# A change to a kernel

A Trainium2 kernel in Tile. Each change is traced through the code before it is run; then its result is given, and at the end why.

## The inputs

From the reference program:

~~~python
D_MODEL = 1024
BATCH = 1
SEQ = 512
DEPTH = 1
CHUNK = 64
D_MIX = D_MODEL
ATTN_HEADS = 8
ATTN_KV_HEADS = 2
HEAD_DIM = 64
ATTN_GROUP = ATTN_HEADS // ATTN_KV_HEADS
WINDOW = 128
WIN_CHUNKS = WINDOW // CHUNK
BAND = (WIN_CHUNKS + 1) * CHUNK
D_ATTN = ATTN_HEADS * HEAD_DIM
D_KV = ATTN_KV_HEADS * HEAD_DIM
POOL_WINDOWS = (2, 4, 8, 16)
POOL_GROUPS = len(POOL_WINDOWS)
D_POOL = D_MIX - D_ATTN
POOL_GROUP_DIM = D_POOL // POOL_GROUPS
D_IN = D_ATTN + 2 * D_KV + D_POOL
REL_BUCKETS = 32
REL_MAX_DIST = 128
PEER_KEYS = 128
PEER_EXPERTS = PEER_KEYS * PEER_KEYS
PEER_HEADS = 8
PEER_TOPK = 16
PEER_QDIM = 256
PEER_HALF = PEER_QDIM // 2
PEER_TOKEN_BLOCK = 128
EPS = 1e-6
NEG_INF = -1e30
DEPTH_2 = 2
GRID_W = 64
CTX_LEN = 256
N_MIXERS = 4
NORM_EPS = 1e-6
ROPE_THETA = 10000.0
BLOCK = 128
NEG_INF_2 = -1e30
DIFF_HEADS = D_MODEL // (2 * HEAD_DIM)
DIFF_V_DIM = 2 * HEAD_DIM
DIFF_QK_WIDTH = 2 * DIFF_HEADS * HEAD_DIM
DIFF_V_WIDTH = DIFF_HEADS * DIFF_V_DIM
def setup_inputs(seed=0):
    out = dict(first_inputs(seed))
    for name, value in second_inputs(seed + 1).items():
        if name != "x":
            out[name + "_2"] = value
    return out
def setup_inputs(seed=0):
    import zlib
    import numpy as np
    out = dict(_drawn_inputs(seed))
    spreads = {}
    factors = {'norm1_g': 4.196,
     'q_norm_g': 8.0,
     'k_norm_g': 8.0,
     'attn_sinks': 8.0,
     'pool_scale': 4.859,
     'norm2_g': 49.881,
     'norm2_2': 10.149,
     'diff_q_norm_2': 8.0,
     'diff_k_norm_2': 8.0,
     'diff_lam_q1_2': 64.0,
     'diff_lam_k1_2': 64.0,
     'diff_lam_q2_2': 200.0,
     'diff_lam_k2_2': 8.0,
     'diff_subln_2': 40.296,
     'rel_bias': 3.129,
     'sc_w_in_2': 3.597,
     'sc_conv_w_2': 3.606,
     'sc_w_out_2': 3.606}
    for name, (base, spread) in spreads.items():
        noise = np.random.default_rng([zlib.crc32(name.encode()), seed]).standard_normal(out[name].shape)
        drawn = base * np.exp(spread * noise) if base else spread * noise
        out[name] = jnp.asarray(drawn.astype(out[name].dtype))
    for name, factor in factors.items():
        out[name] = (out[name] * factor).astype(out[name].dtype)
    return out
~~~

## The kernel

This version passes the check below. Parts that the changes do not touch are left out, as marked.

~~~python
import math
from contextlib import ExitStack, contextmanager
from functools import partial
import numpy as np
import concourse.bass as bass
import concourse.tile as tile
from concourse import mybir
from concourse._compat import with_exitstack
from concourse.masks import make_identity
F32 = mybir.dt.float32
F32R = mybir.dt.float32r
F16 = mybir.dt.float16
U32 = mybir.dt.uint32
I32 = mybir.dt.int32
AF = mybir.ActivationFunctionType
ALU = mybir.AluOpType
AX = mybir.AxisListType
PSUM = bass.MemoryType.PSUM
DRAM = bass.MemoryType.DRAM
P = 128
D = 1024
KT = 8
T = 512
NT = 4
CTX = 256
EPS = 1e-6
NEG = -1e30
LAM_INIT = 0.8 - 0.6 * math.exp(-0.3 * 0)
SQRT_MAX = 1.8446742e19
FF = 2816
FKT = FF // P
TB = 16
NG = 64
HALVES = ((0, 256), (256, T))
ND = T - NG
NB = ND // TB
NACT = 10
NSP = 48
NPRE = 18
NDUR = 26
NMS = 2
NPH = 8
PMB = 4
CROWS = [(0, 1, 16), (1, 2, 8), (2, 3, 5), (3, 4, 4), (4, 5, 3), (5, 8, 2), (8, 16, 1)]
COFF = [0, 16, 24, 29, 33, 36, 38, 40] + list(range(42, 50))
NCAND = 50
GS = 16384.0
VEC = {}
def _vec_layout():
    at = 0
    for name, n in (
        ("norm1_g", 8), ("norm2_g", 8), ("n1_0", 8), ("n1_1", 8), ("n2_0", 8), ("n2_1", 8),
        ("ada_b", 96), ("pool_scale", 4), ("qn", 1), ("kn", 1), ("dqn", 1), ("dkn", 1),
        ("subln", 1), ("conv", 24),
    ):
        VEC[name] = (at, n)
        at += n
    return at
NVEC = _vec_layout()
@with_exitstack
def decoder_kernel(ctx: ExitStack, tc: tile.TileContext, I, out):
    nc = tc.nc
    V, A, G, PE = nc.vector, nc.scalar, nc.gpsimd, nc.tensor
    const = ctx.enter_context(tc.tile_pool(name="const", bufs=1))
    res = ctx.enter_context(tc.tile_pool(name="res", bufs=1))
    wp = ctx.enter_context(tc.tile_pool(name="wp", bufs=4))
    scr = ctx.enter_context(tc.tile_pool(name="scr", bufs=4))
    sm = ctx.enter_context(tc.tile_pool(name="sm", bufs=4))
    mmp = ctx.enter_context(tc.tile_pool(name="mmp", bufs=2, space=PSUM))
    aux = [None, 0]
    drp = ctx.enter_context(tc.tile_pool(name="drp", bufs=1, space=DRAM))
    ident = const.tile([P, P], F32, name="ident")
    make_identity(nc, ident)
    ones = const.tile([P, P], F32, name="ones")
    V.memset(ones, 1.0)
    ident16 = const.tile([P, P], F16, name="ident16")
    V.tensor_copy(ident16, ident)
    mhalf = const.tile([P, 8], F32, name="mhalf")
    V.memset(mhalf, -0.5)
    vec = const.tile([P, NVEC], F32, name="vec")
    nc.sync.dma_start(vec, I["vec"])
    sel = const.tile([P, 8, 16], F32, name="sel")
    nc.gpsimd.dma_start(sel, I["sel"])
    def vc(name, j=0):
        return vec[:, VEC[name][0] + j:VEC[name][0] + j + 1]
    x = res.tile([P, KT, T], F32, name="x")
    for j in range(KT):
        nc.sync.dma_start(x[:, j], I["x"][:, j])
    hi = res.tile([P, KT, T], F32R, name="hi")
    lo = res.tile([P, KT, T], F32R, name="lo")
    acc = res.tile([P, T], F32, name="acc")
    turn = [0]
    def mm_tile(name="mm"):
        turn[0] += 1
        if aux[0] is not None and turn[0] % (aux[1] // 2 + 1):
            return aux[0].tile([P, T], F32, tag="ax", name=name)
        return mmp.tile([P, T], F32, tag="mm", name=name)
    ax_tile = mm_tile
    @contextmanager
    def aux_pool(name, bufs=6):
        with tc.tile_pool(name=name, bufs=bufs, space=PSUM) as p:
            aux[:] = p, bufs
            yield
            aux[0] = None
    def after(inst, first):
        if first is not None:
            tc.add_manual_dep(inst.ins, first.ins.name, mybir.DependencyInfo(
                mybir.DependencyClass.NoSync, mybir.DependencyReason.DATA), reason="pace")
    pe_gate = [None]
    def load_w(src, n=8, pool_lo=False, pool=wp):
        raw = wp.tile([P, 8, P], F32, tag="raw", name="raw", bufs=3)
        wh = pool.tile([P, 8, P], F32R, tag="wh", name="wh", bufs=4)
        wl = pool.tile([P, 8, P], F32R, tag="wl", name="wl", bufs=4)
        nc.sync.dma_start(raw[:, :n], src)
        A.activation(wh[:, :n], raw[:, :n], AF.Copy)
        (G if pool_lo else V).tensor_tensor(wl[:, :n], raw[:, :n], wh[:, :n].bitcast(F32), ALU.subtract)
        return wh, wl
    def mm3(ps, w, xh, xl, n=8, n0=0, start=True, stop=True):
        wh, wl = w
        for i in range(n):
            s = start and i == 0
            PE.matmul(ps, wh[:, i], xh(i), start=s, stop=False)
            PE.matmul(ps, wh[:, i], xl(i), start=False, stop=False)
            PE.matmul(ps, wl[:, i], xh(i), start=False, stop=stop and i == n - 1)
    def part3(ps, w, xh, xl, i, c0, c1, first, last):
        wh, wl = w
        mm = PE.matmul(ps, wh[:, i], xh(i)[:, c0:c1], start=first, stop=False)
        if first:
            after(mm, pe_gate[0])
        PE.matmul(ps, wh[:, i], xl(i)[:, c0:c1], start=False, stop=False)
        PE.matmul(ps, wl[:, i], xh(i)[:, c0:c1], start=False, stop=last)
    def linear(srcs, evac, xh=None, xl=None, N=T, n=8, pool_lo=False, head=None, tail=None, between=None):
        xh = xh or (lambda i: hi[:, i])
        xl = xl or (lambda i: lo[:, i])
        order = list(range(n))
        j0, j1 = 0, len(srcs)
        if head:
            j0 = 4
            ws = [load_w(src, n, pool_lo) for src in srcs[:4]]
            for c0, c1 in head:
                pss = [mm_tile()[:, :c1 - c0] for _ in ws]
                for i in order:
                    for w, ps in zip(ws, pss):
                        part3(ps, w, xh, xl, i, c0, c1, i == order[0], i == order[-1])
                    if between:
                        between()
                for j, ps in enumerate(pss):
                    evac(j, ps, c0, c1)
        if tail:
            j1 -= 4
        for j in range(j0, j1):
            w = load_w(srcs[j], n, pool_lo)
            ps = mm_tile()[:, :N]
            for i in order:
                part3(ps, w, xh, xl, i, 0, N, i == order[0], i == order[-1])
            evac(j, ps, 0, N)
        if tail:
            ranges, then, *pool = tail
            ws = [load_w(src, n, pool_lo, *pool) for src in srcs[j1:]]
            for c0, c1 in ranges:
                for j, w in enumerate(ws):
                    ps = mm_tile()[:, :c1 - c0]
                    for i in order:
                        part3(ps, w, xh, xl, i, c0, c1, i == order[0], i == order[-1])
                    evac(j1 + j, ps, c0, c1)
                then(c0, c1)
    def split(h, l, src, scale=None):
        if scale is None:
            A.activation(h, src, AF.Copy)
            return V.tensor_tensor(l, src, h.bitcast(F32), ALU.subtract)
        else:
            A.activation(h, src, AF.Copy, scale=scale)
            return V.scalar_tensor_tensor(l, src, scale, h.bitcast(F32), ALU.mult, ALU.subtract)
    def ss_add(xt, j, c0, c1, a):
        if j == 0:
            A.activation(a[:, c0:c1], xt[:, j, c0:c1], AF.Square)
        else:
            sq = scr.tile([P, T], F32, tag="s2k", name="sq")
            A.activation(sq[:, :c1 - c0], xt[:, j, c0:c1], AF.Square)
            V.tensor_tensor(a[:, c0:c1], a[:, c0:c1], sq[:, :c1 - c0], ALU.add)
    def rpow(dst, src_ap, n, scale, shape=None):
        t = sm.tile([P, 8], F32, tag="rp", name="rp")
        tv = t[:, :n] if shape is None else t[:, :n].rearrange("p (a b) -> p a b", a=shape[0])
        V.tensor_scalar(tv, src_ap, scale, EPS, ALU.mult, ALU.add)
        G.tensor_tensor(dst, t[:, :n], mhalf[:, :n], ALU.pow)
    def head_rstd(dst, rows, nt):
        rw = scr.tile([P, T], F32, tag="s2k", name="rw")
        A.activation(rw[:16, :nt * P], rows[:16, :nt * P], AF.Copy)
        pt = ax_tile("pt")
        for t in range(nt):
            PE.transpose(pt[:, t * 16:(t + 1) * 16], rw[:16, t * P:(t + 1) * P], ident[:16, :16])
        n = nt * 16
        d = dst.rearrange("p a b -> p (a b)")
        m = sm.tile([P, 64], F32, tag="hm", name="hm", bufs=2)
        y = sm.tile([P, 64], F32, tag="hy", name="hy", bufs=2)
        V.tensor_scalar(m[:, :n], pt[:, :n], 1.0 / 64, EPS, ALU.mult, ALU.add)
        A.activation(y[:, :n], m[:, :n], AF.Sqrt)
        V.reciprocal(y[:, :n], y[:, :n])
        V.tensor_tensor(d, y[:, :n], y[:, :n], ALU.mult)
        V.scalar_tensor_tensor(d, d, -0.5, m[:, :n], ALU.mult, ALU.mult)
        V.scalar_tensor_tensor(d, d, 1.5, y[:, :n], ALU.add, ALU.mult)
    def head_rows(dst, r, nt):
        pt = ax_tile("pt")
        for t in range(nt):
            PE.transpose(pt[:16, t * P:(t + 1) * P], r[:, t], ident)
        A.activation(dst[:16, :nt * P], pt[:16, :nt * P], AF.Copy)
    def add_sq(rows, src, j, first, last, c0=0, c1=T):
        sq = scr.tile([P, T], F32, tag="s2k", name="sq")
        A.activation(sq[:, :c1 - c0], src, AF.Square)
        PE.matmul(rows[:16, c0:c1], sel[:, j], sq[:, :c1 - c0], start=first, stop=last)
    def rstd_bc(a, c0, c1):
        n, nt = c1 - c0, (c1 - c0) // P
        ps = mm_tile("ssp")
        for t in range(nt):
            PE.matmul(ps[:, t * P:(t + 1) * P], a[:, c0 + t * P:c0 + (t + 1) * P], ones, start=True, stop=True)
        r = sm.tile([P, 4], F32, tag="r4", name="r4")
        rpow(r[:, :nt], ps[:, :n].rearrange("p (t n) -> p t n", n=P)[:, :, 0], nt, 1.0 / D)
        pb = mm_tile("rbc")
        for t in range(nt):
            PE.matmul(pb[:, t * P:(t + 1) * P], r[:, t:t + 1].to_broadcast([P, P]), ident, start=True, stop=True)
        return pb[:, :n]
    def norm_apply(xt, c0, c1, a, acol, shcol, oh, ol):
        pb = rstd_bc(a, c0, c1)
        for k in range(KT):
            a0 = scr.tile([P, T], F32, tag="s2k", name="a0")[:, :c1 - c0]
            h, l = oh[:, k, c0:c1], ol[:, k, c0:c1]
            V.scalar_tensor_tensor(a0, xt[:, k, c0:c1], acol(k), pb, ALU.mult, ALU.mult)
            if shcol is None:
                split(h, l, a0)
            else:
                A.activation(h, a0, AF.Identity, bias=shcol(k))
                V.scalar_tensor_tensor(l, a0, shcol(k), h.bitcast(F32), ALU.add, ALU.subtract)
    def normer(acol, shcol=None):
        return lambda c0, c1: norm_apply(x, c0, c1, acc, acol, shcol, hi, lo)
    def add_res(gcol=None, ss=True):
        def ev(j, ps, c0, c1):
            if gcol is None:
                V.tensor_tensor(x[:, j, c0:c1], x[:, j, c0:c1], ps, ALU.add)
            else:
                V.scalar_tensor_tensor(x[:, j, c0:c1], ps, gcol(j), x[:, j, c0:c1], ALU.mult, ALU.add)
            if ss:
                ss_add(x, j, c0, c1, acc)
        return ev
    for j in range(KT):
        split(hi[:, j], lo[:, j], x[:, j], vc("norm1_g", j))
        ss_add(x, j, 0, T, acc)
    mod = res.tile([P, 2, 48], F32, name="mod")
    cmod = res.tile([P, 16], F32, name="cmod")
    acols = res.tile([P, 5, 8], F32, name="acols")
    with tc.tile_pool(name="mix", bufs=1) as mx:
        bias = mx.tile([P, 8, 256], F32, name="bias")
        nc.gpsimd.dma_start(bias, I["bias"])
        sink = mx.tile([P, 8], F32, name="sink")
        nc.gpsimd.dma_start(sink, I["sinks"].to_broadcast([P, 8]))
        rcnt = mx.tile([P, 4, 16], F32, name="rcnt")
        nc.gpsimd.dma_start(rcnt, I["rcnt"])
        poolw = mx.tile([P, 4, P], F32, name="poolw")
        nc.gpsimd.dma_start(poolw, I["pool_w"])
        q1 = mx.tile([P, 4, T], F32, name="q1")
        k1 = mx.tile([P, T], F32, name="k1")
        vT = mx.tile([P, T], F32, name="vT")
        pch = mx.tile([P, 4, T], F32, name="pch")
        vpad = mx.tile([P, NT, 2, P], F32, name="vpad")
        ah = mx.tile([P, 4, T], F32R, name="ah")
        al = mx.tile([P, 4, T], F32R, name="al")
        V.memset(vpad, 0.0)
        auxs = aux_pool("ax1")
        auxs.__enter__()
        rb = mx.tile([P, T], F32, name="rb")
        A.activation(rb, rstd_bc(acc, 0, T), AF.Copy)
        rows1 = ax_tile("rows1")
        def ev_in(j, ps, c0=0, c1=T):
            if j < 5:
                dst = q1[:, j] if j < 4 else k1
                V.tensor_tensor(dst, ps, rb, ALU.mult)
                add_sq(rows1, dst, j, j == 0, j == 4)
            elif j == 5:
                V.tensor_tensor(vT, ps, rb, ALU.mult)
                pv = ax_tile("pv")
                for t in range(NT):
                    PE.transpose(pv[:, t * P:(t + 1) * P], vT[:, t * P:(t + 1) * P], ident)
                pvv = pv.rearrange("p (t n) -> p t n", n=P)
                V.tensor_copy(vpad[:, :, 0, 0:64], pvv[:, :, 0:64])
                V.tensor_copy(vpad[:, :, 1, 64:128], pvv[:, :, 64:128])
            else:
                V.tensor_tensor(pch[:, j - 6], ps, rb, ALU.mult)
        linear([I["w_in"][j] for j in range(6)], ev_in, head=[(0, T)])
        selT = mx.tile([16, P], F32, name="selT")
        nc.gpsimd.dma_start(selT, I["selT"][:, 4])
        rqk = mx.tile([P, NT, 16], F32, name="rqk")
        head_rstd(rqk, rows1, NT)
        rq8 = mx.tile([P, NT, 8], F32, name="rq8")
        V.tensor_scalar(rq8, rqk[:, :, 0:8], 0.125, None, ALU.mult)
        gqk = mx.tile([P, 1], F32, name="gqk")
        V.tensor_tensor(gqk, vc("qn"), vc("kn"), ALU.mult)
        krow = mx.tile([16, T], F32, name="krow")
        head_rows(krow, rqk, NT)
        kb = ax_tile("kb")
        PE.matmul(kb, selT, krow, start=True, stop=True)
        V.scalar_tensor_tensor(k1, k1, gqk, kb, ALU.mult, ALU.mult)
        auxs.__exit__(None, None, None)
        s2c = tc.tile_pool(name="s2a", bufs=2, space=PSUM)
# ... lines 303 to 305 left out
        for t in range(NT):
            k0 = max(t - 1, 0) * P
            nk = (t + 1) * P - k0
            sb = mx.tile([P, 8, 256], F32, tag="sb", name="sb", bufs=2)
            for ip in range(2):
                ps = s2p.tile([P, 2, 2, 256], F32, tag="s2", name="s")
                for i2 in range(2):
                    for hf in range(2):
                        pr = slice(hf * 64, hf * 64 + 64)
                        PE.matmul(ps[:, hf, i2, :nk], q1[pr, 2 * ip + i2, t * P:(t + 1) * P], k1[pr, k0:k0 + nk],
                                  start=True, stop=True)
                for i2 in range(2):
# ... lines 318 to 321 left out
            m = sm.tile([P, 8], F32, tag="m8", name="m8")
            V.tensor_reduce(m, sb[:, :, :nk], AX.X, ALU.max)
            V.tensor_tensor(m, m, sink, ALU.max)
            es = sm.tile([P, 8], F32, tag="es", name="es")
            V.tensor_tensor(es, sink, m, ALU.subtract)
            V.tensor_scalar(m, m, -1.0, None, ALU.mult)
            den = sm.tile([P, 8], F32, tag="den", name="den")
# ... lines 329 to 337 left out
            for s, (hf, kj) in enumerate(steps):
# ... lines 339 to 341 left out
                pT = scr.tile([P, T], F32, tag="s2k", name="pT")
# ... lines 343 to 354 left out
        for g in range(4):
            cur = pch[:, g]
            for lv in range(g + 1):
                sh = 1 << lv
                nxt = mx.tile([P, T], F32, tag="pw", name="pw", bufs=2)
# ... lines 360 to 362 left out
            d = mx.tile([P, T], F32, tag="pd", name="pd", bufs=2)
# ... lines 364 to 372 left out
        auxs.__exit__(None, None, None)
    def col(t2, j):
        return t2[:, j:j + 1]
    def mod_tile(l, j, pool, cs, junk, tag):
        aw = pool.tile([P, D], F32, tag=tag, name="aw", bufs=3)
        nc.gpsimd.dma_start(aw, I["ada_w"][l, j])
        inst = V.tensor_tensor_reduce(junk, aw, cs[:, 0], 1.0, 0.0, ALU.mult, ALU.add, mod[:, l, j:j + 1])
        if l == 0 and j < 16:
            V.tensor_tensor_reduce(junk, aw, cs[:, 1], 1.0, 0.0, ALU.mult, ALU.add, cmod[:, j:j + 1])
        return inst
    def mods_done(l, j0, j1, gains=()):
        at = VEC["ada_b"][0] + 48 * l
        V.tensor_tensor(mod[:, l, j0:j1], mod[:, l, j0:j1], vec[:, at + j0:at + j1], ALU.add)
        for n, src, g in gains:
            V.scalar_tensor_tensor(acols[:, n], src, 1.0, vec[:, VEC[g][0]:VEC[g][0] + 8], ALU.add, ALU.mult)
    @contextmanager
    def mod_work(pool, tiles):
        cs = pool.tile([P, 1, D], F32, name="csw")
        nc.gpsimd.dma_start(cs[:, 0], I["c"].to_broadcast([P, D]))
        A.activation(cs, cs, AF.Silu)
        junk = pool.tile([P, D], F16, name="junk")
        todo = list(tiles)
        def step(k, first=None):
            while todo and k > 0:
                t = todo.pop(0)
                if callable(t):
                    t()
                else:
                    after(mod_tile(*t, pool, cs, junk, "aw"), first)
                    k -= 1
            while todo and callable(todo[0]):
                todo.pop(0)()
        yield step
        step(len(todo))
    gdr = drp.tile([NB, P, P, TB], F32, name="gdr")
    adr = drp.tile([NSP, P, ND], F32, name="adr") if NSP else None
    exc = tc.tile_pool(name="ex", bufs=1)
    ex = exc.__enter__()
    if NG:
        h2n = ex.tile([P, D], F32, name="h2n")
        idx = ex.tile([P, NG], I32, name="idx")
        gwt = ex.tile([P, NG], F32, name="gwt")
        dot = ex.tile([P, NG], F32, name="dot")
        gacc = ex.tile([P, D], F32, name="gacc")
        gjk = ex.tile([P, D], F16, name="gjk")
        fold = ex.tile([P, NG], F32, name="fold")
        nc.gpsimd.dma_start(fold, I["fold"])
    xhd = lambda i: hi[:, i, :ND]
    xld = lambda i: lo[:, i, :ND]
    def expert_up(c0, c1, pool_lo=False, spill=False):
        acts = []
        def ev_u(c, ps, *_):
            at = ex.tile([P, ND], F32, tag="act", name="act", bufs=NACT)
            A.activation(at, ps, AF.Gelu)
            if spill:
                nc.scalar.dma_start(adr[c0 + c], at)
            acts.append(at)
        linear([I["peer_u"][c] for c in range(c0, c1)], ev_u, xhd, xld, ND, pool_lo=pool_lo)
        return acts
    rtc = tc.tile_pool(name="rt", bufs=1)
    rt = rtc.__enter__()
    e1T = rt.tile([P, T], F16, name="e1T")
    e2T = rt.tile([P, T], F16, name="e2T")
    ghi = rt.tile([P, T], F16, name="ghi")
    glo = rt.tile([P, T], F16, name="glo")
    with aux_pool("axr"):
        if NG:
            for q in range(2):
                pn = ax_tile("pn")
                for u in range(4):
                    k = 4 * q + u
                    tmp = scr.tile([P, T], F32, tag="s2k", name="tmp")
                    tm = tmp[:, :P].rearrange("p (r t) -> p r t", t=NG)
                    V.tensor_tensor(tm, hi[:, k, ND:].bitcast(F32).unsqueeze(1).to_broadcast([P, P // NG, NG]),
                                    lo[:, k, ND:].bitcast(F32).unsqueeze(1).to_broadcast([P, P // NG, NG]), ALU.add)
                    PE.transpose(pn[:, u * P:(u + 1) * P], tmp[:, :P], ident)
                A.activation(h2n[:, q * T:(q + 1) * T], pn, AF.Copy)
        with tc.tile_pool(name="rs", bufs=1) as rs:
            skT = rs.tile([P, 16, P], F32, name="skT")
            nc.gpsimd.dma_start(skT, I["subkeys"])
            tv = rs.tile([P, NT, 16, 16], F32, name="tv")
            tiu = rs.tile([P, NT, 16, 16], U32, name="tiu")
            def top16(vals, pos, src, w):
                rep = rs.tile([P, P], F32, tag="rep", name="rep", bufs=3)
                V.max(vals[:, 0:8], src)
                V.max_index(pos[:, 0:8], vals[:, 0:8], src)
                V.match_replace(rep[:, :w], vals[:, 0:8], src, -3.0e38)
                V.max(vals[:, 8:16], rep[:, :w])
                V.max_index(pos[:, 8:16], vals[:, 8:16], rep[:, :w])
            def ev_q(j, ps, c0, c1):
                n = c1 - c0
                qt = rs.tile([P, T], F32, tag="qt", name="qt", bufs=2)
                A.activation(qt[:, :n], ps, AF.Copy)
                pss = mm_tile("pss")
                for t in range(n // P):
                    PE.matmul(pss[:, t * P:(t + 1) * P], qt[:, t * P:(t + 1) * P], skT[:, j], start=True, stop=True)
                sc = rs.tile([P, T], F32, tag="sc", name="sc", bufs=3)
                A.activation(sc[:, :n], pss[:, :n], AF.Copy)
                for t in range(n // P):
                    top16(tv[:, c0 // P + t, j], tiu[:, c0 // P + t, j], sc[:, t * P:(t + 1) * P], P)
            linear([I["peer_wq"][j] for j in range(16)], ev_q, pool_lo=True, head=HALVES)
            expert_up(0, NPRE, True, True)
            tvv = tv.rearrange("p t (h s) k -> p (t h) s k", s=2)
            v1, v2 = tvv[:, :, 0], tvv[:, :, 1]
            cand = rs.tile([P, NT * 8, NCAND], F32, name="cand")
            c0 = 0
            for a0, a1, nb in CROWS:
                na = a1 - a0
                V.tensor_tensor(cand[:, :, c0:c0 + na * nb].rearrange("p g (a b) -> p g a b", b=nb),
                                v1[:, :, a0:a1].unsqueeze(3).to_broadcast([P, NT * 8, na, nb]),
                                v2[:, :, 0:nb].unsqueeze(2).to_broadcast([P, NT * 8, na, nb]), ALU.add)
                c0 += na * nb
            best = rs.tile([P, NT, 8, 16], F32, name="best")
            pos = rs.tile([P, NT, 8, 16], U32, name="pos")
# ... lines 487 to 489 left out
            bmax = rs.tile([P, NT, 8, 1], F32, name="bmax")
            V.tensor_copy(bmax, best[:, :, :, 0:1])
            V.tensor_tensor(best, best, bmax.to_broadcast([P, NT, 8, 16]), ALU.subtract)
            A.activation(best, best, AF.Exp)
            gsum = rs.tile([P, NT, 8], F32, name="gsum")
            V.tensor_reduce(gsum, best, AX.X, ALU.add)
            V.reciprocal(gsum, gsum)
            gts = rs.tile([P, NT, 16, 8], F32, name="gts")
            V.tensor_tensor(gts.rearrange("p t k h -> p t h k"), best,
                            gsum.unsqueeze(3).to_broadcast([P, NT, 8, 16]), ALU.mult)
            SH = [P, NT, 16, 8]
            pc = rs.tile(SH, F16, name="pc")
            V.tensor_copy(pc.rearrange("p t k h -> p t h k"), pos)
            li = rs.tile([P, 2, 16, NT, 8], F16, name="li")
            for s in range(2):
                V.tensor_copy(li[:, s], tiu.rearrange("p t (h s) k -> p s k t h", s=2)[:, s])
            dl = rs.tile([P, 15, NT, 8], F16, name="dl")
            V.tensor_tensor(dl, li[:, 0, 1:16], li[:, 0, 0:15], ALU.subtract)
            def over_k(ap):
                return ap.unsqueeze(2).to_broadcast(SH)
            e1 = rs.tile(SH, F16, name="e1")
            e2 = rs.tile(SH, F16, name="e2")
            V.tensor_copy(e1, over_k(li[:, 0, 0]))
            for a in range(1, 16):
                msk = rs.tile(SH, F16, tag="msk", name="msk", bufs=2)
                prd = rs.tile(SH, F16, tag="prd", name="prd", bufs=2)
# ... lines 516 to 523 left out
            bb = rs.tile(SH, F16, name="bb")
            V.tensor_copy(bb, e2)
            for b in range(16):
                msk = rs.tile(SH, F16, tag="msk", name="msk", bufs=2)
# ... lines 528 to 530 left out
                else:
                    prd = rs.tile(SH, F16, tag="prd", name="prd", bufs=2)
                    V.tensor_tensor(prd, msk, over_k(li[:, 1, b]), ALU.mult)
                    V.tensor_tensor(e2, e2, prd, ALU.add)
            if NG:
                idf = rs.tile([P, P], F32, name="idf")
                V.scalar_tensor_tensor(idf, e1[:, NT - 1].rearrange("p k h -> p (k h)"), float(P),
                                       e2[:, NT - 1].rearrange("p k h -> p (k h)"), ALU.mult, ALU.add)
                idi = rs.tile([P, P], I32, name="idi")
# ... lines 540 to 549 left out
            for t in range(-(-ND // P)):
                ts = slice(t * P, (t + 1) * P)
                p16 = mmp.tile([P, 2, P], F16, tag="mm", name="p16")
# ... lines 553 to 558 left out
                gsc = rs.tile([P, P], F32, tag="gsc", name="gsc", bufs=2)
# ... lines 560 to 562 left out
        with tc.tile_pool(name="gb", bufs=2) as gb:
            iot = gb.tile([P, P, TB], F16, name="iot", bufs=1)
            G.iota(iot, [[1, P], [0, TB]], base=0, channel_multiplier=0, allow_small_or_imprecise_dtypes=True)
            for b in range(NB):
                bs = slice(b * TB, (b + 1) * TB)
                def bc(tl):
                    return tl[:, bs].unsqueeze(1).to_broadcast([P, P, TB])
                oa = gb.tile([P, P, TB], F16, tag="oa", name="oa")
                ob = gb.tile([P, P, TB], F16, tag="ob", name="ob", bufs=1)
                oh = gb.tile([P, P, TB], F16, tag="oh", name="oh")
                ol = gb.tile([P, P, TB], F16, tag="ol", name="ol")
# ... lines 574 to 577 left out
                gst = gb.tile([P, P, TB], F32, tag="gst", name="gst")
# ... lines 579 to 592 left out
    with tc.tile_pool(name="ev", bufs=1) as ev_:
        cs = ev_.tile([P, 2, D], F32, name="cs")
# ... lines 595 to 598 left out
        def dve_gated(inst):
            after(inst, gate[0])
        def modulation(n):
            dve_gated(mod_tile(0, n, ev_, cs, gjk, "gu"))
        def ev_last(j, ps, c0, c1):
            e1_ = T if c1 == ND else c1
            V.tensor_tensor(x[:, j, c0:c1], x[:, j, c0:c1], ps, ALU.add)
            ss_add(x, j, c0, e1_, acc)
        def norm_l0(c0, c1):
            normer(lambda k: col(acols[:, 0], k), lambda k: col(mod[:, 0], k))(c0, T if c1 == ND else c1)
        def gather(up, s):
            gu = ev_.tile([P, D], F32, tag="gu", name="gu", bufs=3)
            nc.gpsimd.indirect_dma_start(
                out=gu, out_offset=None, in_=I["peer_ur" if up else "peer_vr"],
                in_offset=bass.IndirectOffsetOnAxis(ap=idx[:, s:s + 1], axis=0))
            if up:
                dve_gated(V.tensor_tensor_reduce(gjk, gu, h2n, 1.0, 0.0, ALU.mult, ALU.add, dot[:, s:s + 1]))
            elif s == 0:
                dve_gated(V.tensor_scalar(gacc, gu, dot[:, s:s + 1], None, ALU.mult))
            else:
                dve_gated(V.scalar_tensor_tensor(gacc, gu, dot[:, s:s + 1], gacc, ALU.mult, ALU.add))
        def gates_on():
            A.activation(dot, dot, AF.Gelu)
            V.tensor_tensor(dot, dot, gwt, ALU.mult)
# ... lines 623 to 638 left out
        for g in range(16):
            gt = ev_.tile([P, NB, 8, TB], F32, tag="gt", name="gt", bufs=1)
# ... lines 641 to 646 left out
            for c in range(8):
                if g * 8 < NSP:
                    at = ex.tile([P, ND], F32, tag="act", name="act", bufs=NACT)
# ... lines 650 to 654 left out
                ph = ev_.tile([P, ND], F32R, tag="ph", name="ph", bufs=NPH)
                pl = ev_.tile([P, ND], F32R, tag="pl", name="pl", bufs=NPH)
# ... lines 657 to 662 left out
            if g == 14:
                V.tensor_tensor(cmod, cmod, vec[:, VEC["ada_b"][0]:VEC["ada_b"][0] + 16], ALU.add)
                mods_done(0, 0, 40, ((0, mod[:, 0, 8:16], "n1_0"), (1, mod[:, 0, 32:40], "n2_0"),
                                     (4, cmod[:, 8:16], "n1_0")))
            if NG and g == 15:
                for j in range(KT):
                    pf = mm_tile("pf")
                    PE.matmul(pf[:, :NG], gacc[:, j * P:(j + 1) * P], fold, start=True, stop=True)
                    V.tensor_tensor(x[:, j, ND:], x[:, j, ND:], pf[:, :NG], ALU.add)
            linear([I["peer_v"][g, j] for j in range(8)], add_res(ss=False) if g < 15 else ev_last,
                   lambda i: phs[i], lambda i: pls[i], ND,
                   tail=None if g < 15 else (((0, 256), (256, ND)), norm_l0))
    auxs.__exit__(None, None, None)
    exc.__exit__(None, None, None)
    with tc.tile_pool(name="da", bufs=1) as da:
        q2 = da.tile([P, 8, T], F32, name="q2")
        k2 = da.tile([P, 8, T + CTX], F32, name="k2")
        vn = da.tile([P, 8, 6, P], F32, name="vn")
        rq = da.tile([P, NT, 16], F32, name="rq")
        nlam = da.tile([P, 1], F32, name="nlam")
        lc = da.tile([P, 4], F32, name="lc")
        with tc.tile_pool(name="dp", bufs=1) as dp:
            lam4 = dp.tile([P, 4, 64], F32, name="lam4")
            nc.gpsimd.dma_start(lam4, I["lam"].to_broadcast([P, 4, 64]))
            lj = dp.tile([P, 64], F32, name="lj")
            le = dp.tile([P, 2], F32, name="le")
# ... lines 689 to 703 left out
            cosT = dp.tile([P, T], F32, name="cosT")
            sinT = dp.tile([P, T], F32, name="sinT")
            rotm = dp.tile([P, P], F32, name="rotm")
            nc.gpsimd.dma_start(cosT, I["cosT"])
            nc.gpsimd.dma_start(sinT, I["sinT"])
            nc.gpsimd.dma_start(rotm, I["rotm"])
            xc = vn.rearrange("p a b c -> p (a b c)")[:, :KT * CTX].rearrange("p (k t) -> p k t", k=KT)
            nc.gpsimd.dma_start(xc, I["ctx"])
            ch = dp.tile([P, KT, CTX], F32R, name="ch")
            cl = dp.tile([P, KT, CTX], F32R, name="cl")
            selT = dp.tile([16, 8, P], F32, name="selT")
            nc.gpsimd.dma_start(selT, I["selT"])
            cacc = dp.tile([P, CTX], F32, name="cacc")
            for j in range(KT):
                ss_add(xc, j, 0, CTX, cacc)
            norm_apply(xc, 0, CTX, cacc, lambda k: col(acols[:, 4], k), lambda k: col(cmod, k), ch, cl)
            def rope(dst, xg, c0=0, c1=T):
                n = c1 - c0
                pr = mm_tile("pr")[:, :n]
                PE.matmul(pr, rotm, xg, start=True, stop=True)
                V.tensor_tensor(dst, xg, cosT[:, c0:c1], ALU.mult)
                t2 = scr.tile([P, T], F32, tag="s2k", name="t2")[:, :n]
                V.tensor_tensor(t2, pr, sinT[:, c0:c1], ALU.mult)
                V.tensor_tensor(dst, dst, t2, ALU.add)
            with aux_pool("ax2"):
                rows = ax_tile("rows")
                def ev_q2(j, ps, c0, c1):
                    add_sq(rows, ps, j, j == 0 and c0 == 0, j == 7, c0, c1)
                    xg = scr.tile([P, T], F32, tag="s2k", name="xg")[:, :c1 - c0]
                    A.activation(xg, ps, AF.Copy, scale=vc("dqn"))
                    rope(q2[:, j, c0:c1], xg, c0, c1)
                linear([I["w_q2"][j] for j in range(8)], ev_q2, head=HALVES)
                head_rstd(rq, rows, NT)
                V.tensor_scalar(rq, rq, -0.125, None, ALU.mult)
                krow = dp.tile([16, T + CTX], F32, name="krow")
                head_rows(krow, rq, NT)
                rows = ax_tile("rows")
                rowc = ax_tile("rowc")
                for j in range(8):
                    w = load_w(I["w_k2"][j])
                    ps = mm_tile()
                    mm3(ps, w, lambda i: hi[:, i], lambda i: lo[:, i])
                    psc = mm_tile("psc")
                    mm3(psc[:, :CTX], w, lambda i: ch[:, i], lambda i: cl[:, i])
                    add_sq(rows, ps, j, j == 0, j == 7)
                    xg = scr.tile([P, T], F32, tag="s2k", name="xg")
                    A.activation(xg, ps, AF.Copy, scale=vc("dkn"))
                    rope(k2[:, j, :T], xg)
                    add_sq(rowc, psc[:, :CTX], j, j == 0, j == 7, 0, CTX)
                    A.activation(k2[:, j, T:], psc[:, :CTX], AF.Copy, scale=vc("dkn"))
                    pb = ax_tile("pb")
                    PE.matmul(pb, selT[:, j], krow[:, :T], start=True, stop=True)
                    V.tensor_tensor(q2[:, j], q2[:, j], pb, ALU.mult)
                rk = dp.tile([P, 6, 16], F32, name="rk")
                head_rstd(rk[:, 0:4], rows, 4)
                head_rstd(rk[:, 4:6], rowc, 2)
                head_rows(krow, rk, 4)
                head_rows(krow[:, T:], rk[:, 4:6], 2)
                for j in range(8):
                    w = load_w(I["w_v2"][j])
                    ps = mm_tile()
                    mm3(ps, w, lambda i: hi[:, i], lambda i: lo[:, i])
                    psc = mm_tile("psc")
                    mm3(psc[:, :CTX], w, lambda i: ch[:, i], lambda i: cl[:, i])
                    vt = dp.tile([P, T + CTX], F32, tag="vt", name="vt", bufs=1)
                    A.activation(vt[:, :T], ps, AF.Copy)
                    A.activation(vt[:, T:], psc[:, :CTX], AF.Copy)
                    p1 = ax_tile("p1")
                    for t in range(4):
                        PE.transpose(p1[:, t * P:(t + 1) * P], vt[:, t * P:(t + 1) * P], ident)
                    p2 = ax_tile("p2")
                    for t in range(2):
                        PE.transpose(p2[:, t * P:(t + 1) * P], vt[:, (4 + t) * P:(5 + t) * P], ident)
                    V.tensor_copy(vn[:, j, 0:4].rearrange("p a b -> p (a b)"), p1)
                    A.activation(vn[:, j, 4:6].rearrange("p a b -> p (a b)"), p2[:, :CTX], AF.Copy)
                    for c0, c1 in ((0, T), (T, T + CTX)):
                        pb = ax_tile("pb")
                        PE.matmul(pb[:, :c1 - c0], selT[:, j], krow[:, c0:c1], start=True, stop=True)
                        V.tensor_tensor(k2[:, j, c0:c1], k2[:, j, c0:c1], pb[:, :c1 - c0], ALU.mult)
        NK = T + CTX
        with tc.tile_pool(name="at", bufs=4) as at:
            pend = []
            def later():
                if pend:
                    pend.pop(0)()
            def attn_out(h, aT, th):
                W = 2 * P
                ts = slice(th * W, th * W + W)
                st = {}
                def pv(c0, c1):
                    if c0 == 0:
                        st["po"] = mm_tile("po")
                    for c in range(c0, c1):
                        PE.matmul(st["po"][:, :W], vn[:, h, c], aT[:, c], start=c == 0, stop=c == 5)
                    if c1 == 6:
                        st["oT"] = scr.tile([P, T], F32, tag="s2k", name="oT")
                        A.activation(st["oT"][:, :W], st["po"][:, :W], AF.Copy)
                def norm():
                    pn = mm_tile("pn")[:, :W]
                    for t in range(2):
                        PE.transpose(pn[:, t * P:(t + 1) * P], st["oT"][:, t * P:(t + 1) * P], ident)
                    sq = scr.tile([P, T], F32, tag="s2k", name="sq")[:, :W]
                    A.activation(sq, pn, AF.Square)
                    ss = sm.tile([P, 2], F32, tag="ss", name="ss")
                    V.tensor_reduce(ss, sq.rearrange("p (t n) -> p t n", n=P), AX.X, ALU.add)
                    msk = sm.tile([P, 2], F32, tag="msk", name="msk")
                    V.tensor_scalar(msk, ss, lc[:, 3:4], 1.0 - LAM_INIT, ALU.is_lt, ALU.mult)
                    r2 = sm.tile([P, 2], F32, tag="r2", name="r2")
# ... lines 812 to 814 left out
                    st["on"] = scr.tile([P, T], F32, tag="s2k", name="on")
                    V.tensor_tensor(st["on"][:, :W].rearrange("p (t n) -> p t n", n=P),
                                    pn.rearrange("p (t n) -> p t n", n=P),
                                    r2.unsqueeze(2).to_broadcast([P, 2, P]), ALU.mult)
                def fin():
                    pq = mm_tile("pq")[:, :W]
                    for t in range(2):
                        PE.transpose(pq[:, t * P:(t + 1) * P], st["on"][:, t * P:(t + 1) * P], ident)
                    split(hi[:, h, ts], lo[:, h, ts], pq, vc("subln"))
                return [partial(pv, 0, 6), norm, fin]
            def scores(h2, t, m, ccs, pms):
                ts = slice(t * P, (t + 1) * P)
                qi = 4 * m + h2
                sps = [s2p.tile([P, 1024], F32, tag="s2", name="sp") for _ in range(2)]
# ... lines 829 to 832 left out
                for e in range(2):
                    sp, cc = sps[e], ccs[e]
                    mx_ = sm.tile([P, 1], F32, tag="mx", name="mx")
                    V.tensor_reduce(mx_, sp[:, :NK], AX.X, ALU.min)
                    pm = (wp.tile([P, NK], F32, tag="wl", name="pm") if m else
                          at.tile([P, NK], F32, tag="pm", name="pm", bufs=PMB))
                    A.activation(pm, sp[:, :NK], AF.Exp, bias=mx_, scale=-1.0, accum_out=cc[:, m:m + 1])
                    pms[e].append(pm)
            def combine(cc, p0, p1_):
                V.reciprocal(cc, cc)
                V.tensor_tensor(cc, cc, lc[:, 0:2], ALU.mult)
                A.activation(p0, p0, AF.Copy, scale=cc[:, 0:1])
                V.scalar_tensor_tensor(p0, p1_, cc[:, 1:2], p0, ALU.mult, ALU.add)
            def turn_over(p0, aT, t):
                ts = slice((t % 2) * P, (t % 2 + 1) * P)
                p1 = mm_tile("p1")
                for c in range(4):
                    PE.transpose(p1[:, c * P:(c + 1) * P], p0[:, c * P:(c + 1) * P], ident)
                p2 = mm_tile("p2")
                for c in range(2):
                    PE.transpose(p2[:, c * P:(c + 1) * P], p0[:, (4 + c) * P:(5 + c) * P], ident)
                A.activation(aT[:, 0:4, ts], p1.rearrange("p (c n) -> p c n", n=P), AF.Copy)
                V.tensor_copy(aT[:, 4:6, ts], p2[:, :CTX].rearrange("p (c n) -> p c n", n=P))
            with tc.tile_pool(name="s2b", bufs=3, space=PSUM) as s2p:
                prev = None
                for u in range(17):
                    cur = None
                    if u < 16:
                        h2, t = divmod(u, 4)
                        if t % 2 == 0:
                            aTs = [at.tile([P, 6, 2 * P], F32, tag="aT", name="aT") for _ in range(2)]
                        cur = (h2, t, [sm.tile([P, 2], F32, tag="cc", name="cc") for _ in range(2)], ([], []), aTs)
# ... lines 865 to 881 left out
        with tc.tile_pool(name="wt2", bufs=4) as wt:
# ... lines 883 to 885 left out
    def ffn(l):
# ... lines 887 to 892 left out
        with (tc.tile_pool(name=f"ff{l}", bufs=2) as fp, tc.tile_pool(name=f"fa{l}", bufs=1) as ap_,
              mod_work(ap_, tiles) as mod_step, aux_pool(f"axf{l}"),
              tc.tile_pool(name=f"wt{l}", bufs=4) as wt):
            xh, xl = (lambda i: hi[:, i]), (lambda i: lo[:, i])
            k0 = 0
            for gn in (8, 7, 7):
                hid = [[fp.tile([P, T], F32R, tag=n, name=n, bufs=12) for _ in range(gn)] for n in ("ph", "pl")]
                def ev_h(jj, ps, c0, c1, pg=[None]):
                    c, up = divmod(jj, 2)
                    if not up:
                        pg[0] = ps
                        return
                    sg = scr.tile([P, T], F32, tag="s2k", name="sg")[:, :c1 - c0]
                    A.activation(sg, pg[0], AF.Silu)
                    V.tensor_tensor(sg, sg, ps, ALU.mult)
                    inst = split(hid[0][c][:, c0:c1], hid[1][c][:, c0:c1], sg)
                    if c1 == T:
                        mod_step(2, inst)
# ... lines 911 to 914 left out
                def ev_add(j, ps, c0, c1):
                    res_(j, ps, c0, c1)
                    if last and l == 1:
                        nc.sync.dma_start(out[:, j, c0:c1], x[:, j, c0:c1])
# ... lines 919 to 925 left out
    with tc.tile_pool(name="sc1", bufs=1) as sp1, mod_work(sp1, mod_tiles) as mod_step, aux_pool("ax5"), \
            tc.tile_pool(name="wt3", bufs=4) as wt:
        ch = sp1.tile([P, KT, T], F32R, name="ch")
        cl = sp1.tile([P, KT, T], F32R, name="cl")
        cgu, gates = {}, {}
        def ev_c(n, ps, c0, c1):
            j, s = divmod(n, 3)
            if s == 0:
                if c0 == 0:
                    cgu[j] = [sp1.tile([P, T], F32, tag=n_, name=n_, bufs=2) for n_ in ("cg", "cu")]
# ... lines 936 to 954 left out
def _lay(w):
    k, n = w.shape
    return np.ascontiguousarray(w.reshape(k // P, P, n // P, P).transpose(2, 1, 0, 3))
def _cols(v):
    return v.reshape(-1, P).T
def _bucket(rel):
    nb, me = 16, 8
    n = np.abs(rel)
    nf = np.maximum(n, 1).astype(np.float32)
    large = me + (np.log(nf / np.float32(me)) / np.float32(math.log(128 / me)) * np.float32(nb - me)).astype(np.int32)
    large = np.minimum(large, nb - 1)
    return np.where(rel > 0, nb, 0) + np.where(n < me, n, large)
def _arrays(i):
# ... lines 968 to 971 left out
    order = [h for n in range(4) for h in (n, n + 4)]
# ... lines 973 to 976 left out
    rows = np.concatenate([i["rel_bias"], np.full((1, 8), NEG, f)], axis=0)
# ... lines 978 to 1020 left out
    parts = {
# ... lines 1022 to 1025 left out
        "qn": np.tile(i["q_norm_g"][0], 2)[:, None], "kn": np.tile(i["k_norm_g"][0], 2)[:, None],
        "dqn": np.tile(i["diff_q_norm_2"][0], 2)[:, None], "dkn": np.tile(i["diff_k_norm_2"][0], 2)[:, None],
# ... lines 1028 to 1031 left out
def kernel(**inputs):
# ... lines 1033 to 1036 left out
    aps = {
        k: nc.dram_tensor(f"in_{k}", v.shape, mybir.dt.from_np(v.dtype), kind="ExternalInput").ap()
        for k, v in arrays.items()
    }
    out = nc.dram_tensor("out_y", (P, KT, T), F32, kind="ExternalOutput").ap()
# ... lines 1042 to 1047 left out
~~~

## The check

Each version is built for the chip and then run in the instruction-level simulator with its race detector on. The run must end, and the outputs must be finite and agree with the reference within bounds. A version can fail by a data race, a semaphore race, a deadlock, NaN or inf, wrong values, a read of memory that it has not written, or a refusal by the build. The simulator fills memory that was never written with NaN and refuses most reads of bytes that still belong to an earlier tile. Tile gives a tile its slot at its first write; tiles of one tag take their slots in the order in which the code first writes them, while other ready work may be reordered; a deadlock over slots is found when the kernel is built.

## Change 1, to the kernel above

~~~diff
--- before.py
+++ after.py
@@ -39,6 +39,7 @@
 NPRE = 18
 NDUR = 26
 NMS = 2
+DEFER = 1
 NPH = 8
 PMB = 4
 CROWS = [(0, 1, 16), (1, 2, 8), (2, 3, 5), (3, 4, 4), (4, 5, 3), (5, 8, 2), (8, 16, 1)]
@@ -90,6 +91,7 @@
     lo = res.tile([P, KT, T], F32R, name="lo")
     acc = res.tile([P, T], F32, name="acc")
     turn = [0]
+    held = []
     def mm_tile(name="mm"):
         turn[0] += 1
         if aux[0] is not None and turn[0] % (aux[1] // 2 + 1):
@@ -144,6 +146,8 @@
                         part3(ps, w, xh, xl, i, c0, c1, i == order[0], i == order[-1])
                     if between:
                         between()
+                    if i >= order[DEFER] and held:
+                        held.pop()()
                 for j, ps in enumerate(pss):
                     evac(j, ps, c0, c1)
         if tail:
@@ -163,7 +167,9 @@
                     for i in order:
                         part3(ps, w, xh, xl, i, c0, c1, i == order[0], i == order[-1])
                     evac(j1 + j, ps, c0, c1)
-                then(c0, c1)
+                if c0 != ranges[-1][0]:
+                    then(c0, c1)
+            held.append(partial(then, *ranges[-1]))
     def split(h, l, src, scale=None):
         if scale is None:
             A.activation(h, src, AF.Copy)
@@ -714,9 +720,6 @@
             selT = dp.tile([16, 8, P], F32, name="selT")
             nc.gpsimd.dma_start(selT, I["selT"])
             cacc = dp.tile([P, CTX], F32, name="cacc")
-            for j in range(KT):
-                ss_add(xc, j, 0, CTX, cacc)
-            norm_apply(xc, 0, CTX, cacc, lambda k: col(acols[:, 4], k), lambda k: col(cmod, k), ch, cl)
             def rope(dst, xg, c0=0, c1=T):
                 n = c1 - c0
                 pr = mm_tile("pr")[:, :n]
@@ -733,6 +736,9 @@
                     A.activation(xg, ps, AF.Copy, scale=vc("dqn"))
                     rope(q2[:, j, c0:c1], xg, c0, c1)
                 linear([I["w_q2"][j] for j in range(8)], ev_q2, head=HALVES)
+                for j in range(KT):
+                    ss_add(xc, j, 0, CTX, cacc)
+                norm_apply(xc, 0, CTX, cacc, lambda k: col(acols[:, 4], k), lambda k: col(cmod, k), ch, cl)
                 head_rstd(rq, rows, NT)
                 V.tensor_scalar(rq, rq, -0.125, None, ALU.mult)
                 krow = dp.tile([16, T + CTX], F32, name="krow")
~~~

### Trace

1. The diff, hunk by hunk.
 - `DEFER = 1` is a Python constant.
 - `held = []` is a Python list of callables.
 - In `linear`, the head loop gains `if i >= order[DEFER] and held: held.pop()()`. This places a norm (PSUM tiles `ssp` and `rbc`, scratch `a0`, writes to `hi`/`lo`) among the head matmuls.
 - In `linear`, the tail runs `then` for every range but the last. The last is stored in `held`.
 - The eight `ss_add(xc, ...)` and the context `norm_apply` leave their place after `cacc`.
 - The same lines return inside `aux_pool("ax2")`, after the `w_q2` linear. They touch `xc` (a view of `vn`), `cacc`, `ch`, `cl` and two PSUM tiles.

2. Mechanics of the deferral. With `ranges = ((0, 256), (256, ND))`, the first trip has c0 = 0, which differs from 256, so `then(0, 256)` runs. The second trip has c0 = 256 and skips it. After the loop `partial(then, 256, ND)` is stored. In a later head linear, `order` is 0..7: i = 0 issues its four `part3` and pops nothing, i = 1 issues four more and pops the norm, and i = 2..7 find an empty list. `linear` calls without `head` never pop.

3. Do the head matmuls read columns that the deferred norm has not yet written? For `w_q2`, `head=HALVES`, and the first range is (0, 256). Trips 0 and 1 read `xh(i)[:, 0:256]`, already normed by the early `then`. The deferred call goes through `norm_l0`, where c1 = ND = 448 becomes T, so it writes 256..512. The second head range (256, 512) is traced after the pop at i = 1 of the first. It reads new values, closed by `for c0, c1 in head:` being outside the `i` loop.

4. PSUM slots at the `w_q2` pop. `mmp` has 2 banks and `ax2` has 6, 8 in all. `turn[0] % 4` sends every fourth tile to `mmp`. `rows` is created first, but its first write is in `add_sq`, within the evacuation, so it has no slot yet. Live at the pop are the four `pss`, then `ssp` and `rbc`. Six consecutive turns contain one or two multiples of 4, so at most 5 tiles sit in `ax` and at most 2 in `mm`. `ssp` is released after `rpow`, and `rbc` after the last of the eight `scalar_tensor_tensor`. Neither release needs a `pss` evacuation. The evacuation then adds `rows` and `pr`, which can take those slots. No slot cycle follows.

5. Do the norm's matmuls break the open accumulation groups? The Trainium skill, on the PSUM page, says a `first_mm` clears bits over its whole 2 KiB bank. Each tile here is [P, 512] F32, exactly one bank, and two live tiles do not share one. The four `pss` groups in progress keep their bits. The norm's VectorE reads are of `ssp` and `rbc`, in banks other than the four being accumulated.

6. The moved context norm. `xc` is a view of `vn`, and its DMA stays in front. The first write to `vn` as values is `V.tensor_copy(vn[:, j, 0:4]...)` in the `w_v2` loop, traced after the moved lines. `ch` and `cl` are first read in `mm3(psc[:, :CTX], w, lambda i: ch[:, i], ...)` of the `w_k2` loop, also after. `cmod` and `acols[:, 4]` are written at g == 14. `cacc` is written at j = 0 over 0..256 before it is summed. The two extra PSUM tiles come when all the q evacuations are traced and only `rows` must persist, so slots remain. This hunk closes.

7. What lies between the `norm_l0` tail and its pop? The printed lines read `vn`, `xc`, lambda and rope inputs, and none of them reads `hi` or `lo` before the `w_q2` linear. `x`, `acc`, `acols` and `mod` live in `res`, so closing `ex` and `ev_` takes none of them away. This place closes, apart from lines 689 to 703, left out.

8. What about the other tail producer, the first mixer's output projection? Lines 364 to 372 are left out, so its call is not visible. What the printed lines show: before them `hi`/`lo` hold only `split(hi[:, j], lo[:, j], x[:, j], vc("norm1_g", j))`. After them `peer_wq` consumes `hi`/`lo` with `head=HALVES`, and the name `h2n` denotes the second normalised stream. The vector `norm2_g` is in `VEC`, and no printed line applies it. So the norm2 call lies in a left-out part before the peer section, and the split into halves that `peer_wq` takes up matches a `tail` with `HALVES`. If so, norm2 for columns 256..512 is now held until trip i = 1 of the `peer_wq` head.

9. Does anything read those columns between the tail and `peer_wq`? Yes. Under `with aux_pool("axr")`, before any `linear`, is the block for `NG`:
 `V.tensor_tensor(tm, hi[:, k, ND:].bitcast(F32)..., lo[:, k, ND:].bitcast(F32)..., ALU.add)`.
 ND = 512 - 64 = 448, so it reads columns 448..511, inside the deferred 256..512. For q = 0, u = 0 it reads k = 0, for q = 1, u = 0 it reads k = 4, and the last trip reads k = 7. All eight run in program order ahead of `linear([I["peer_wq"][j] ...])`, where the pop is. Tile's dependencies follow traced order: the later norm writes become a write after these reads, so no race arises and no later value is supplied.

10. What do the reads return? The initial `split` wrote `hi`/`lo` over all 512 columns, so the bytes are written and belong to the same `res` tiles. There is no NaN fill and no foreign-tile refusal. For k = 0 to 3 the values are `x * norm1_g` for the original x: no mixer residual, no rms factor, and the wrong gain (`norm1_g` is multiplied by 4.196 in the inputs, `norm2_g` by 49.881).

11. Where do they go? `A.activation(h2n[:, q * T:(q + 1) * T], pn, AF.Copy)` keeps them. `gather` uses them in `V.tensor_tensor_reduce(gjk, gu, h2n, ..., dot[:, s:s + 1])`. `gates_on` applies Gelu to `dot`, and `gacc` is weighted by it. At g == 15 `V.tensor_tensor(x[:, j, ND:], x[:, j, ND:], pf[:, :NG], ALU.add)` adds the result to the last 64 tokens. The routing comes from `peer_wq` after the pop and is right, so correct experts are weighted by wrong pre-activations. The error enters x for 64 of 512 tokens and spreads through the later attention. It stays finite.

12. Remaining places: the tails and heads of `ffn`, `w_o2` and `sc1` sit in left-out lines, and whether each held norm meets a head linear before its reader cannot be told. `mm_tile` reads the current `aux` at call time, so a norm popped under another pool does not write a closed one.

13. Weighing. The slot pressure, the accumulation groups and the moved context norm all close. The fault met first is the `h2n` read of columns 448..511 ahead of the pop, which holds on every schedule provided the hidden mixer tail uses `tail`, as step 8 infers. The run should end without a race and give finite outputs that disagree with the reference. The remaining doubt is that unseen call and the size of the experts' share.

Verdict before the run: it gives wrong values (chance of passing: 7 in 100).

### Result

The version deadlocked.

~~~text
DeadlockException: Deadlock detected!
Tile wh_15020 (needed by I-15023, InstActivation from kernel.py::117) is waiting for a slot of tag 'wh' (without tag= or offset=, a tile's tag is its name) of pool 'wp' (bufs=4); all of that tag's slots are held by wh_14666, wh_14672, wh_14678, wh_14684.
Tile raw_15145 (needed by I-15148, InstDMACopy from kernel.py::116) is waiting for a slot of tag 'raw' (without tag= or offset=, a tile's tag is its name) of pool 'wp' (bufs=3); all of that tag's slots are held by raw_15019, raw_15061, raw_15103.
Tile pr_14847 (needed by I-14848, InstMatmult from kernel.py::726) is waiting for a slot of tag 'mm' of pool 'mmp' (bufs=2); all of that tag's slots are held by mm_14692, rows_14664.
If the tiles on a line above must be live at the same time, raise bufs= for their tag or give some of them another tag.
  line 1048, in kernel: with tile.TileContext(nc) as tc:
~~~

## Trying a fix

The last message line decides: `pr_14847` waits for tag 'mm' (bufs=2), held by `rows_14664` and `mm_14692`. With `bufs=6`, `mm_tile` sends every fourth turn to `mmp`. `rows` takes one such turn, the fourth `pss` tile the next. `held.pop()()` now spends two turns on `ssp` and `rbc`, so j = 1's `pr` draws `mmp`, formerly j = 3's. `mm_14692` is released by j = 3's evacuation, whose `sq` follows j = 1's `t2` in tag 's2k'; `t2` needs that `pr`. The 'wh' and 'raw' waits follow. `rows`, living through all evacuations, must stay out of `mmp`, whatever the phase. Step 9's `h2n` read is also real, likely stale, and belongs behind the pop. A linear without a half-width head needs its held norm first.

~~~diff
--- before.py
+++ after.py
@@ -137,4 +137,6 @@
         order = list(range(n))
         j0, j1 = 0, len(srcs)
+        if held and (not head or head[0][1] > HALVES[0][1]):
+            held.pop()()
         if head:
             j0 = 4
@@ -443,15 +445,4 @@
     glo = rt.tile([P, T], F16, name="glo")
     with aux_pool("axr"):
-        if NG:
-            for q in range(2):
-                pn = ax_tile("pn")
-                for u in range(4):
-                    k = 4 * q + u
-                    tmp = scr.tile([P, T], F32, tag="s2k", name="tmp")
-                    tm = tmp[:, :P].rearrange("p (r t) -> p r t", t=NG)
-                    V.tensor_tensor(tm, hi[:, k, ND:].bitcast(F32).unsqueeze(1).to_broadcast([P, P // NG, NG]),
-                                    lo[:, k, ND:].bitcast(F32).unsqueeze(1).to_broadcast([P, P // NG, NG]), ALU.add)
-                    PE.transpose(pn[:, u * P:(u + 1) * P], tmp[:, :P], ident)
-                A.activation(h2n[:, q * T:(q + 1) * T], pn, AF.Copy)
         with tc.tile_pool(name="rs", bufs=1) as rs:
             skT = rs.tile([P, 16, P], F32, name="skT")
@@ -478,4 +469,15 @@
                     top16(tv[:, c0 // P + t, j], tiu[:, c0 // P + t, j], sc[:, t * P:(t + 1) * P], P)
             linear([I["peer_wq"][j] for j in range(16)], ev_q, pool_lo=True, head=HALVES)
+            if NG:
+                for q in range(2):
+                    pn = ax_tile("pn")
+                    for u in range(4):
+                        k = 4 * q + u
+                        tmp = scr.tile([P, T], F32, tag="s2k", name="tmp")
+                        tm = tmp[:, :P].rearrange("p (r t) -> p r t", t=NG)
+                        V.tensor_tensor(tm, hi[:, k, ND:].bitcast(F32).unsqueeze(1).to_broadcast([P, P // NG, NG]),
+                                        lo[:, k, ND:].bitcast(F32).unsqueeze(1).to_broadcast([P, P // NG, NG]), ALU.add)
+                        PE.transpose(pn[:, u * P:(u + 1) * P], tmp[:, :P], ident)
+                    A.activation(h2n[:, q * T:(q + 1) * T], pn, AF.Copy)
             expert_up(0, NPRE, True, True)
             tvv = tv.rearrange("p t (h s) k -> p (t h) s k", s=2)
@@ -730,5 +732,6 @@
                 V.tensor_tensor(dst, dst, t2, ALU.add)
             with aux_pool("ax2"):
-                rows = ax_tile("rows")
+                turn[0] += 1
+                rows = aux[0].tile([P, T], F32, tag="ax", name="rows")
                 def ev_q2(j, ps, c0, c1):
                     add_sq(rows, ps, j, j == 0 and c0 == 0, j == 7, c0, c1)
~~~

Four consecutive head tiles put exactly one in `mmp`, so with `rows` in `ax` each pool keeps a slot or more for `ssp`, `rbc` and `pr` at any phase: `ax` holds 4 of 6, `mmp` 1 of 2. The extra `turn` keeps the later rotation. `h2n` now follows the pop and precedes its printed readers. The doubt is the left-out heads and tails of `ffn`, `w_o2` and `sc1`, which the deadlock kept from being reached. Chance of passing: 77 in 100.

The patched version passed the check.

The pass confirms that the build found slots and the outputs agreed; the patched version was not run on a chip. The patch cures the fault. That `rows` "must stay out of `mmp`" is too strict: the change moves four turns, two for each norm, from before `rows` to after it, so `rows` held an `mmp` slot at the same residue before the change, and that version passed. Taking it out of `mmp` is one cure. "Needs its held norm first" is too broad: a linear matters only where it reads `hi` or `lo`, or where its evacuation changes what the held norm reads, such as `x` or `acc`. The guard gives up the overlap there, and no run tested it or the `h2n` move alone. The later `rows` and `rowc` still depend on the residue.

## Why change 1 failed

A tile cannot wait for whichever PSUM pool has room: `mm_tile` fixes the pool from `turn[0]` at the call, and tiles of one tag are first written in code order. Before the change, the `mm` turn after the accumulators fell on the `pr` of j = 3, traced after both reads of the last accumulator, so the evacuation could free that slot first.

On a chip. The build stops while the instructions are being ordered, so no program exists and nothing reaches a chip.

The trace in hindsight. Step 4 went wrong. It counted tiles up to the pop, found room, and then said of `rows` and `pr` that they "can take those slots". Freed `ax` slots are no help to a `pr` assigned to `mm`, and the step never followed the `s2k` order through the evacuations. Trying the four residues for `rows` would have shown that residue 0 is bad. Step 13 carried the error on: it counted the slot pressure as closed and expected the run to end, while the build already stops at the slot cycle.

Steps 8 to 11 named a second fault, the `h2n` read of columns 448..511 ahead of the pop. No run showed it by itself, since the build stopped first, and it rests on an inferred tail call. The patched version does not have that order: it moves the `h2n` block after the `peer_wq` linear.

To carry over. When a change moves or inserts PSUM tile requests under a counter that picks the pool, replay the counter for each possible starting residue and check each pool by itself, following the in-order first writes of the scratch tag that the evacuations share.
